# A change to a kernel

A Trainium2 kernel in raw Bass. Each change is traced through the code before it is run; then its result is given, and at the end why.

## The inputs

From the reference program:

~~~python
D_MODEL = 2048
BATCH = 1
SEQ = 256
DEPTH = 2
N_HEADS_MLA = 8
QK_NOPE_DIM = 128
QK_ROPE_DIM = 64
V_HEAD_DIM = 128
Q_LORA_RANK = 512
KV_LORA_RANK = 256
D_MLA = N_HEADS_MLA * V_HEAD_DIM
ROPE_THETA = 10000.0
Q_BLOCK = 128
POOL_WINDOWS = (2, 4, 8, 16)
N_POOL_GROUPS = 4
POOL_GROUP_DIM = 128
D_POOL = N_POOL_GROUPS * POOL_GROUP_DIM
N_CONV_HEADS = 4
CONV_HEAD_DIM = 128
D_CONV = N_CONV_HEADS * CONV_HEAD_DIM
CONV_WIDTH = 3
D_MIX = D_MLA + D_POOL + D_CONV
SPLIT_SIZES = (Q_LORA_RANK, KV_LORA_RANK, QK_ROPE_DIM, D_MLA, D_POOL, D_POOL, D_CONV, D_CONV, D_CONV, D_CONV)
D_IN_PROJ = sum(SPLIT_SIZES)
LN_EPS = 1e-5
RMS_EPS = 1e-6
DEEPNORM_ALPHA = (2 * DEPTH) ** 0.25
DEEPNORM_BETA = (8 * DEPTH) ** -0.25
DEPTH_2 = 1
HEAD_DIM = D_MODEL // 16
FOX_HEADS = 6
SWA_HEADS = 6
SWA_KV_HEADS = 2
MEM_HEADS = 4
MEM_LEN = 256
WINDOW = 128
D_FF = 5632
EPS = 1e-6
NEG_INF = -1e30
FOX_W = FOX_HEADS * HEAD_DIM
SWA_Q_W = SWA_HEADS * HEAD_DIM
MEM_W = MEM_HEADS * HEAD_DIM
def setup_inputs(seed=0):
    out = dict(first_inputs(seed))
    for name, value in second_inputs(seed + 1).items():
        if name != "x":
            out[name + "_2"] = value
    return out
def setup_inputs(seed=0):
    import zlib
    import numpy as np
    out = dict(_drawn_inputs(seed))
    spreads = {}
    factors = {'emb_ln_g': 4.604,
     'emb_ln_b': 4.037,
     'q_norm_g': 8.0,
     'kv_norm_g': 8.0,
     'pool_scale': 3.94,
     'b_out': 18.048,
     'ln_g': 3.582,
     'ln_b': 2.944,
     'ffn1_norm_2': 6.46,
     'mix_norm_2': 6.278,
     'mem_norm_2': 8.0,
     'fox_q_gain_2': 8.0,
     'fox_k_gain_2': 8.0,
     'swa_q_gain_2': 8.0,
     'swa_k_gain_2': 8.0,
     'swa_sinks_2': 31.352,
     'mem_q_gain_2': 8.0,
     'mem_k_gain_2': 8.0,
     'ffn2_norm_2': 7.394}
    for name, (base, spread) in spreads.items():
        noise = np.random.default_rng([zlib.crc32(name.encode()), seed]).standard_normal(out[name].shape)
        drawn = base * np.exp(spread * noise) if base else spread * noise
        out[name] = __import__('jax').numpy.asarray(drawn.astype(out[name].dtype))
    for name, factor in factors.items():
        out[name] = (out[name] * factor).astype(out[name].dtype)
    return out
~~~

## The kernel

This version passes the check below. Parts that the changes do not touch are left out, as marked.

~~~python
from contextlib import ExitStack
import numpy as np
import concourse.bass as bass
from concourse import mybir
F32 = mybir.dt.float32
F32R = mybir.dt.float32r
I32 = mybir.dt.int32
ALU = mybir.AluOpType
ACT = mybir.ActivationFunctionType
AX = mybir.AxisListType
P = 128
D = 2048
S = 256
KT = D // P
TB = S // P
DEPTH = 2
HEADS = 8
ROPE = 64
QLAT, KVLAT = 512, 256
KQ, KKV = QLAT // P, KVLAT // P
GROUPS = 4
WINDOWS = (2, 4, 8, 16)
FOX, SWA, SWA_KV, MEM = 6, 6, 2, 4
SWA_WINDOW = 128
FF = 5632
FT = FF // P
CHUNKS = 2
CT = FT // CHUNKS
HALF = CT // 2
LN_EPS, RMS_EPS = 1e-5, 1e-6
ALPHA = (2 * DEPTH) ** 0.25
MLA_SCALE = (128 + ROPE) ** -0.5
HEAD_SCALE = 128 ** -0.5
NEG = -1e30
FAR = 1e32
INV_2PI = float(1 / (2 * np.pi))
MAGIC = 1.5 * 2.0 ** 23
PI_A = 6.28125
PI_B = float(np.float32(np.round((2 * np.pi - PI_A) * 2 ** 20) / 2 ** 20))
PI_C = float(2 * np.pi - PI_A - PI_B)
PI_IN = float(np.nextafter(np.float32(np.pi), np.float32(0)))
COLUMNS, AT = [], {}
def _column(name, width):
    AT[name] = (sum(w for _, w in COLUMNS), width)
    COLUMNS.append((name, width))
# ... lines 46 to 53 left out
NPAR = sum(w for _, w in COLUMNS)
class Region:
    def __init__(self, name, slabs, pieces, tiles, groups):
        self.name, self.n, self.pieces, self.tiles, self.groups = name, slabs, pieces, tiles, groups
        self.blocks = sum(pieces)
def plan():
    regions = [Region("mem_k", 4, (8, 8), 4, 2), Region("mem_v", 4, (8, 8), TB, 2)]
# ... lines 61 to 66 left out
    for part in (1, 2):
# ... lines 68 to 70 left out
        for c in range(CHUNKS):
            regions += [Region(f"up{part}{c}", 2 * CT, (8, 8), 2 * CT, 2),
                        Region(f"down{part}{c}", 2 * KT, (6, 5), KT, 2)]
    s = t = g = pairs = 0
    used = {}
    for r in regions:
        r.s0, r.t0, r.g0 = s, t, g
        s, t, g = s + r.n, t + r.tiles, g + r.n * r.groups
        r.kind = next((k for n, k in (("up", "tile"), ("down", "down"), ("uq", "uq"), ("uk", "uk"), ("uv", "uv"),
                                      ("pool", "pool"), ("mem_v", "natural"), ("nat", "natural"))
                       if r.name.startswith(n)), "tile")
        r.layer = int(r.name[-1]) if r.name[-1].isdigit() else 0
# ... lines 83 to 88 left out
        used[r.array] = r.a0 + r.n
        r.looped = r.name.startswith(("up", "down"))
        r.first = 4 if r.name in ("up10", "up20") else 0
        if r.looped:
            assert r.s0 % 4 == 0 and r.t0 % 2 == 0
        r.pair0 = pairs
        if r.name.startswith("up"):
# ... lines 96 to 98 left out
REGIONS = plan()
REG = {r.name: r for r in REGIONS}
ORDER = [r.name for r in REGIONS]
SLABS = REGIONS[-1].s0 + REGIONS[-1].n
GROUPS_ALL = REGIONS[-1].g0 + REGIONS[-1].n * REGIONS[-1].groups
RAW = 4
SPLIT = 2
def region_of(s):
    return next(r for r in REGIONS if r.s0 <= s < r.s0 + r.n)
def released(s, piece):
    r = region_of(s)
    at = r.g0 + (s - r.s0) * r.groups
    if r.name[:2] == "uv" or piece == 1:
        return at + r.groups
    return at + {2: 1, 3: 1, 8: 4, 4: 2}[r.groups]
NORMS = ([("mem", False, True), ("emb", True, True)]
         + [(f"ln{layer}", True, layer < DEPTH - 1) for layer in range(DEPTH)]
         + [("ffn1", False, True), ("mix", False, True), ("ffn2", False, True)])
NORM = {}
for _i, (_n, _m, _s) in enumerate(NORMS):
    NORM[_n] = dict(i=_i, mean=_m, split=_s, means=sum(x[1] for x in NORMS[:_i]), splits=sum(x[2] for x in NORMS[:_i]))
MEM_STEPS = {("mem_k", 2): [("square", 0)], ("mem_k", 3): [("headnorm", 0)],
             ("mem_v", 0): [("square", 1)], ("mem_v", 1): [("headnorm", 1)]}
def layer_steps(layer):
    steps = {}
    def put(slot, *step):
        for name, first in (("in_a", 0), ("uq", 16), ("uk", 20), ("uv", 21), ("in_b", 23), ("pool", 47)):
            r = REG[f"{name}{layer}"]
            if first <= slot < first + r.n:
                steps.setdefault((r.name, slot - first), []).append(step)
# ... lines 129 to 145 left out
MLA_ALL = DEPTH * HEADS
FOX0, SWA0, MEM0 = 4, 10, 0
PAIRS = ["mem_q", "mem_q", "fox_k", "fox_q", "fox_k", "fox_q", "fox_k", "fox_q", "swa_k", "swa_q", "swa_q", "swa_q"]
def mix_steps():
    steps = {}
    def put(slot, *step):
        where = ("nat", slot) if slot < 8 else ("heads", slot - 8) if slot < 32 else ("after", slot - 32)
        steps.setdefault(where, []).append(step)
    def head(slot, n):
        put(slot, "scores", MLA_ALL + n)
        put(slot + 1, "turn", MLA_ALL + n)
        put(slot + 2, "mixv", MLA_ALL + n)
# ... lines 158 to 170 left out
def in_order(steps):
    rank = {"mixv": 0, "turn": 1, "silu": 2, "square": 3, "headnorm": 3}
    return {k: sorted(v, key=lambda x: rank.get(x[0], 4)) for k, v in steps.items()}
STEPS = dict(MEM_STEPS)
# ... lines 175 to 177 left out
STEPS = in_order(STEPS)
AFTER = max(k[1] for k in STEPS if k[0] == "after") + 1
def build(nc, t):
    with ExitStack() as ctx:
        cursor = [(nc.sbuf_base + 31) // 32 * 32]
        def at(name, shape, dt, offset=None):
            size = int(np.prod(shape[1:])) * 4
            if offset is None:
                offset = cursor[0]
                cursor[0] += (size + 31) // 32 * 32
            return nc.alloc_sbuf_tensor_at(name, shape, dt, offset=offset)
        raw = at("raw", [P, RAW, 16 * P], F32)
        high = at("high", [P, SPLIT, 16 * P], F32R)
        low = at("low", [P, SPLIT, 16 * P], F32R)
        xs = at("xs", [P, KT, 2 * S], F32R)
        x = at("x", [P, KT, S], F32)
# ... lines 194 to 197 left out
        KB = 1024
# ... lines 199 to 242 left out
        def bank(name, shape):
            return ctx.enter_context(nc.psum_tensor(name, shape, F32))
# ... lines 245 to 249 left out
        def sem(name):
            return ctx.enter_context(nc.semaphore(name))
        loaded = [sem(f"loaded{i}") for i in range(RAW)]
        highs = sem("highs")
        lows_a = sem("lows_a")
        lows_b = sem("lows_b")
# ... lines 256 to 281 left out
        def p_(name, i=0, n=1):
            o, w = AT[name]
            assert i + n <= w
            return par[:, o + i:o + i + n]
        ident = p_("ident", 0, P)
        ones = p_("ones", 0, P)
        def blocks_of(name):
            return p_(name, 0, TB * S).rearrange("p (b s) -> p b s", b=TB)
        upto, causal, dist = blocks_of("upto"), blocks_of("causal"), blocks_of("dist")
        def walk(eng, slot, between, chain=None):
            for name in ORDER:
                r = REG[name]
                between(name)
                if r.looped:
                    first = r.first
                    for k in range(first):
                        slot(r, k, None)
                    runs = (r.n - first) // 4 - 1
                    with eng.Fori(0, runs) as i:
                        if chain:
                            chain.enter(i, r)
                        for k in range(first, first + 4):
                            slot(r, k, i)
                        if chain:
                            chain.leave(runs, r)
                    for k in range(first + 4 * runs, r.n):
                        slot(r, k, None)
                else:
                    for k in range(r.n):
                        slot(r, k, None)
            between("end")
        def val(base, per, i):
            return base if i is None else i * per + base
        def following(r, k, i):
            if i is not None or k + 1 < r.n:
                return r, k + 1, i
            at_ = ORDER.index(r.name) + 1
            return (REG[ORDER[at_]], 0, None) if at_ < len(ORDER) else None
        def free_after(r, k, i, piece):
            if i is not None:
                return val(r.g0 + (k - 2) * r.groups + piece + 1, 4 * r.groups, i)
            s = r.s0 + k - SPLIT
            return released(s, piece) if s >= 0 else None
        def wait_slot_free(eng, r, k, i, piece):
            v = free_after(r, k, i, piece)
            if v is not None:
                eng.wait_ge(products, v)
        def steps_at(r, k, i):
            return STEPS.get((r.name, k), []) if i is None else []
        def after_steps(name):
            return [x for k in range(AFTER) for x in STEPS.get(("after", k), [])] if name == "mixout" else []
        def norms_before(name):
            return {"mem_k": ["mem"], "in_a0": ["emb"], "in_a1": ["ln0"], "up10": ["ln1", "ffn1"],
                    "nat": ["mix"], "up20": ["ffn2"]}.get(name, [])
        def mix_split(name):
            return {"out0": 0, "out1": 1, "mixout": 2}.get(name)
        def tiles_done(r, k, i):
            T = r.t0
            if r.kind == "tile":
                return [(k, 4, r.g0 + 2 * k + 2, 8)]
            if r.kind == "down":
                return [(k // 2, 2, r.g0 + 2 * k + 2, 8)] if k % 2 else []
            at_ = r.g0 + r.groups * k
            if r.kind == "uq":
                return [(3 * k + m, 0, at_ + 1 + m, 0) for m in range(3)]
            if r.kind in ("uk", "pool"):
                return [(m, 0, at_ + 1 + m, 0) for m in range(r.groups)]
            if r.kind == "uv":
                return [(TB * k + m, 0, at_ + 1 + m, 0) for m in range(TB)]
            return [(TB * (k // 4) + m, 0, at_ + 2, 0) for m in range(TB)] if k % 4 == 3 else []
        def natural_dest(r, tile):
            dest = {"mem_v": memv, "nat": v_nat}.get(r.name, v_mla)
            c = tile // TB
            return dest[:, tile % TB, 512 * c:512 * (c + 1)]
# ... lines 356 to 390 left out
        def blocks_seen(kind):
            return [(b, c) for b in range(TB) for c in range(TB) if kind == "mem" or c <= b]
        def pair_of(p):
            if p < 2:
                return memk[:, 2 * p:2 * p + 2, :], "mem_k"
            return feat[:, 2 * (p - 2):2 * (p - 2) + 2, :], PAIRS[p - 2]
        def pair_stored(p):
            return REG["mem_k"].t0 + 2 * p + 2 if p < 2 else REG["heads"].t0 + 2 * (p - 2) + 2
        def flat(a):
            return a.rearrange("p b s -> p (b s)")
        def norm_ready(name):
            return {"ffn1": (normed_t, KT * (NORM["ln1"]["i"] + 1)),
                    "mix": (stored, REG["nat"].t0), "ffn2": (stored, REG["up20"].t0), "mem": (mem_in, 16),
                    "emb": (x_in, 16), "ln0": (stored, REG["in_a1"].t0), "ln1": (stored, REG["up10"].t0)}[name]
        def gate_stored(n):
            layer, m = n // 16, n % 16
            if m < 8:
                return REG[f"in_a{layer}"].t0 + 8 + m + 1
            g, e = (m - 8) // 2, (m - 8) % 2
            return REG[f"in_b{layer}"].t0 + 6 * g + (4 if e == 0 else 6)
        block = ctx.enter_context(nc.Block())
        @block.sync
        def _(eng):
            eng.dma_start(memx[:, :, :], t["mem"]).then_inc(mem_in, 16)
            eng.dma_start(par[:, :], t["par"]).then_inc(par_in, 16)
            eng.dma_start(pos[:, :], t["positions"]).then_inc(pos_in, 16)
            def slot(r, k, i):
                s = r.s0 + k
                if i is not None or s >= RAW:
                    eng.wait_ge(lows_a, val(s - RAW + 1, 4, i))
                    eng.wait_ge(lows_b, val(s - RAW + 1, 4, i))
                eng.dma_start(raw[:, s % RAW, 0:r.blocks * P],
                              t[r.array][val(r.a0 + k, 4, i), :, :]).then_inc(loaded[s % RAW], 16)
                if r.name == "mem_k" and k == 3:
                    eng.dma_start(x[:, :, :], t["x"]).then_inc(x_in, 16)
                    eng.dma_start(wf[:, :], t["wf"]).then_inc(wf_in, 16)
            def between(name):
                if name == "end":
                    eng.wait_ge(stored, REGIONS[-1].t0 + REGIONS[-1].tiles)
                    eng.dma_start(t["out"], x[:, :, :]).then_inc(out_done, 16)
                    eng.wait_ge(out_done, 16)
            walk(eng, slot, between)
        @block.tensor
        def _(eng):
            def product(bank_, hi, lo, moving, start, stop):
                eng.matmul(bank_[:, :], hi, moving, start=start, stop=False)
                return eng.matmul(bank_[:, S:2 * S], lo, moving[:, 0:S], start=False, stop=stop)
            def product_natural(bank_, still, hi, lo, b, start, stop):
                xh, xl = still[:, b * P:(b + 1) * P], still[:, S + b * P:S + (b + 1) * P]
                eng.matmul(bank_[:, :], xh, hi, start=start, stop=False)
                eng.matmul(bank_[:, :], xl, hi, start=False, stop=False)
                return eng.matmul(bank_[:, :], xh, lo, start=False, stop=stop)
            def sum_over_features(out, tiles):
                for n, a in enumerate(tiles):
                    last = eng.matmul(out, ones, a, start=(n == 0), stop=(n == len(tiles) - 1))
                return last
            def slot(r, k, i):
                for step in steps_at(r, k, i):
                    do(*step)
                s = r.s0 + k
                pos_ = s % SPLIT
                def piece_ready(piece):
                    eng.wait_ge((lows_a, lows_b)[piece], val(s + 1, 4, i))
                def bank_free(tile, per):
                    if r.t0 + tile >= 2:
                        eng.wait_ge(stored, val(r.t0 + tile - 1, per, i))
                    return acc[(r.t0 + tile) % 2]
                def hl(b):
                    b += (8 - r.pieces[0]) * (b >= r.pieces[0])
                    return high[:, pos_, b * P:(b + 1) * P], low[:, pos_, b * P:(b + 1) * P]
                if r.kind == "tile":
                    a = bank_free(k, 4)
                    for b in range(KT):
                        if b % 8 == 0:
                            piece_ready(b // 8)
                        if k == 0 and mix_split(r.name) is not None and b % 4 == 0:
                            eng.wait_ge(mix_l, 4 * mix_split(r.name) + b // 4 + 1)
                        if k == 0 and norms_before(r.name):
                            eng.wait_ge(split_l, KT * NORM[norms_before(r.name)[-1]]["splits"] + b + 1)
                        last = product(a, *hl(b), xs[:, b, :], b == 0, b == KT - 1)
                        if b % 8 == 7:
                            last.then_inc(products, 1)
                elif r.kind == "down":
                    half = k % 2
                    eng.wait_ge(hidden_done, r.hidden0 + HALF * (half + 1))
                    a = bank_free(k // 2, 2) if not half else acc[(r.t0 + k // 2) % 2]
                    for b in range(HALF):
                        if b in (0, r.pieces[0]):
                            piece_ready(int(b > 0))
                        last = product(a, *hl(b), hidden[:, HALF * half + b, :], half == 0 and b == 0,
                                       half == 1 and b == HALF - 1)
                        if b in (r.pieces[0] - 1, HALF - 1):
                            last.then_inc(products, 1)
                elif r.kind in ("uq", "uk"):
                    eng.wait_ge(lat_ready, r.layer + 1)
                    per, src = (KQ, 0) if r.kind == "uq" else (KKV, KQ)
                    for m in range(r.groups):
                        a = bank_free(k * r.groups + m, 0)
                        for b in range(per):
                            if m * per + b in (0, r.pieces[0]):
                                piece_ready(int(m * per + b > 0))
                            last = product(a, *hl(m * per + b), lats[:, src + b, :], b == 0, b == per - 1)
                        last.then_inc(products, 1)
                elif r.kind == "pool":
                    piece_ready(0)
                    piece_ready(1)
                    for g in range(GROUPS):
                        a = bank_free(g, 0)
                        eng.wait_ge(pool_ready, GROUPS * r.layer + g + 1)
                        product(a, *hl(g), pooled[:, g, :], True, True).then_inc(products, 1)
                elif r.kind == "uv":
                    piece_ready(0)
                    piece_ready(1)
                    for b in range(TB):
                        a = bank_free(TB * k + b, 0)
                        for c in range(KKV):
                            w = slice(c * 8 * P, c * 8 * P + 512)
                            last = product_natural(a, lats[:, KQ + c, :], high[:, pos_, w], low[:, pos_, w], b,
                                                   c == 0, c == KKV - 1)
                        last.then_inc(products, 1)
                else:
                    if k == 0 and norms_before(r.name):
                        eng.wait_ge(split_l, KT * (NORM[norms_before(r.name)[-1]]["splits"] + 1))
                    for piece in range(2):
                        piece_ready(piece)
                        for b in range(TB):
                            tile = TB * (k // 4) + b
                            a = bank_free(tile, 0) if k % 4 == 0 and piece == 0 else acc[(r.t0 + tile) % 2]
                            for c in range(2 * piece, 2 * piece + 2):
                                w = slice(c * 512, (c + 1) * 512)
                                kt = 4 * (k % 4) + c
                                last = product_natural(a, xs[:, kt, :], high[:, pos_, w], low[:, pos_, w], b,
                                                       kt == 0, kt == KT - 1)
                        last.then_inc(products, 1)
            def do(kind, *a):
                if kind == "lat_scale":
                    eng.wait_ge(lat_sq_done, a[0] + 1)
                    sum_over_features(sums[:, 0:S], [lat_sq[:, n, :] for n in range(KQ)])
                    sum_over_features(sums[:, S:2 * S], [lat_sq[:, n, :] for n in range(KQ, KQ + KKV)])\
                        .then_inc(lat_sums, 1)
                elif kind == "headnorm":
                    p = a[0]
                    eng.wait_ge(pair_sq, p + 1)
                    if p:
                        eng.wait_ge(pair_var, p)
                    if p == 2:
                        eng.wait_ge(decay_done, FOX)
                    eng.matmul(sums[:, :], ones, scale_a[:, :], start=True, stop=True).then_inc(pair_sum, 1)
                elif kind == "forget":
                    eng.wait_ge(split_l, KT * (NORM["mix"]["splits"] + 1))
                    eng.wait_ge(wf_split, 1)
                    for b in range(TB):
                        out_ = sums[:, 8 * b:8 * b + FOX]
                        for kt in range(KT):
                            xh, xl = xs[:, kt, b * P:(b + 1) * P], xs[:, kt, S + b * P:S + (b + 1) * P]
                            eng.matmul(out_, xh, wfh[:, kt, :], start=(kt == 0), stop=False)
                            eng.matmul(out_, xl, wfh[:, kt, :], start=False, stop=False)
                            last = eng.matmul(out_, xh, wfl[:, kt, :], start=False, stop=(kt == KT - 1))
                    last.then_inc(logits, 1)
                elif kind == "decay":
                    h = a[0]
                    eng.wait_ge(logf, 1)
                    if h == 0:
                        for b in range(TB):
                            for c in range(TB):
                                last = eng.matmul(sums[:, 8 * b:8 * b + FOX], upto[:, c, b * P:(b + 1) * P],
                                                  fz[:, 0, c, :], start=(c == 0), stop=(c == TB - 1))
                        last.then_inc(cum_sum, 1)
                        eng.wait_ge(cum_done, 1)
                    else:
                        eng.wait_ge(decay_done, h)
                    for c in range(TB):
                        last = eng.matmul(sums[:, 0:S], lf_rows[:, h, c, :], upto[:, c, :],
                                          start=(c == 0), stop=(c == TB - 1))
                    last.then_inc(decay_sum, 1)
                elif kind == "scores":
                    n = a[0]
                    what, h, qk, _, _ = head_spec(n)
                    if n >= 2:
                        eng.wait_ge(shifted, n - 1)
                    if what == "mla":
                        layer = n // HEADS
                        eng.wait_ge(stored, REG[f"in_b{layer}"].t0)
                        eng.wait_ge(roped, 2 * layer + 2)
                    else:
                        eng.wait_ge(stored, REG["heads"].t0)
                        p = {"mem": h // 2, "fox": 3 + 2 * (h // 2), "swa": 9 + h // 2}[what]
                        eng.wait_ge(pair_done, 2 + p + 1)
                    for b in range(TB):
                        for m, (qc, kc) in enumerate(qk):
                            last = eng.matmul(score[n % 2][:, b, :], qc[:, b * P:(b + 1) * P], kc,
                                              start=(m == 0), stop=(m == len(qk) - 1))
                    last.then_inc(scores_done, 1)
                elif kind == "turn":
                    n = a[0]
                    eng.wait_ge(probs, 2 * n + 2)
                    if n:
                        eng.wait_ge(turned_s, n)
                    for b, c in blocks_seen(head_spec(n)[0]):
                        last = eng.transpose(turn_ps[:, c, b * P:(b + 1) * P], prob[:, n % 2, b, c * P:(c + 1) * P], ident)
                    last.then_inc(turns, 1)
                elif kind == "mixv":
                    n = a[0]
                    what, _, _, v, _ = head_spec(n)
                    eng.wait_ge(turned_s, n + 1)
                    if n:
                        eng.wait_ge(head_out, n)
                    o_ = 0 if what == "mem" else P
                    eng.matmul(head_ps[:, 0:S], v[0], turned[:, 0, :], start=True, stop=False)
                    eng.matmul(head_ps[:, o_:S], v[1], turned[:, 1, o_:S], start=False, stop=True).then_inc(mixed, 1)
            def norm(name):
                c = NORM[name]
                if c["mean"]:
                    eng.wait_ge(*norm_ready(name))
                    if name == "emb":
                        eng.wait_ge(pair_var, 2)
                    sum_over_features(sums[:, 0:S], [x[:, kt, :] for kt in range(KT)]).then_inc(mean_sum, 1)
                for kt in range(KT):
                    if kt % 4 == 0:
                        eng.wait_ge(squares, 4 * c["i"] + kt // 4 + 1)
                    last = eng.matmul(sums[:, S:2 * S], ones, square[:, kt, :], start=(kt == 0), stop=(kt == KT - 1))
                last.then_inc(sumsq, 1)
            def between(name):
                if name == "mem_k":
                    eng.wait_ge(par_in, 16)
                for step in after_steps(name):
                    do(*step)
                for n in norms_before(name):
                    norm(n)
            walk(eng, slot, between)
        @block.scalar
        def _(eng):
            def split_high(r, k, i):
                s = r.s0 + k
                eng.wait_ge(loaded[s % RAW], val(16 * (s // RAW + 1), 16, i))
                for piece, n in enumerate(r.pieces):
                    wait_slot_free(eng, r, k, i, piece)
                    at_ = piece * r.pieces[0] * P
                    eng.activation(high[:, s % SPLIT, piece * 8 * P:(8 * piece + n) * P],
                                   raw[:, s % RAW, at_:at_ + n * P], ACT.Copy).then_inc(highs, 1)
            def slot(r, k, i):
                nxt = following(r, k, i)
                if nxt:
                    split_high(*nxt)
                for step in steps_at(r, k, i):
                    do(*step)
                for tile, per, prod_, pper in tiles_done(r, k, i):
                    T = r.t0 + tile
                    eng.wait_ge(products, val(prod_, pper, i))
                    if r.kind in ("natural", "uv"):
                        eng.activation(natural_dest(r, tile)[:, 0:S], acc[T % 2][:, 0:S], ACT.Copy)\
                            .then_inc(low_ready, 1)
                        continue
                    if T >= 2:
                        eng.wait_ge(stored, val(T - 1, per, i))
                    eng.activation(lowsum[:, T % 2, :], acc[T % 2][:, S:2 * S], ACT.Copy,
                                   scale=0.5 if r.kind == "down" else 1.0).then_inc(low_ready, 1)
                    if r.name[:2] == "up" and k % 2 == 0:
                        pair = r.pair0 + k // 2
                        eng.wait_ge(stored, val(T + 1, per, i))
                        if i is not None or pair:
                            eng.wait_ge(hidden_done, val(pair, 2, i))
                        eng.activation(silu_g[:, :], gate[:, :], ACT.Silu).then_inc(silu_done, 1)
            def do(kind, *a):
                if kind == "lat_square":
                    eng.wait_ge(stored, REG[f"in_a{a[0]}"].t0 + KQ + KKV)
                    eng.activation(lat_sq[:, :, :], lat[:, 0:KQ + KKV, :], ACT.Square).then_inc(lat_sq_done, 1)
                elif kind == "lat_scale":
                    eng.wait_ge(lat_var, a[0] + 1)
                    eng.activation(scale_b[:, :], scale_a[:, :], ACT.Sqrt).then_inc(lat_root, 1)
                elif kind == "silu":
                    n, dest = a
                    eng.wait_ge(stored, gate_stored(n))
                    if n:
                        eng.wait_ge(gated, n)
                    eng.activation(up[:, :], mix[:, dest, :], ACT.Exp, scale=-1.0).then_inc(gate_exp, 1)
                elif kind == "square":
                    p = a[0]
                    eng.wait_ge(stored, pair_stored(p))
                    if p:
                        eng.wait_ge(pair_done, p)
                    eng.activation(scale_a[:, :], flat(pair_of(p)[0]), ACT.Square).then_inc(pair_sq, 1)
                elif kind == "headnorm":
                    p = a[0]
                    eng.wait_ge(pair_var, p + 1)
                    eng.activation(scale_a[:, :], scale_b[:, :], ACT.Ln).then_inc(pair_ln, 1)
                    eng.wait_ge(pair_ln, p + 1)
                    eng.activation(scale_a[:, :], scale_a[:, :], ACT.Exp, scale=-0.5).then_inc(pair_exp, 1)
                elif kind == "forget":
                    eng.wait_ge(logit_in, 1)
                    eng.activation(fz[:, 2, :, :], fz[:, 1, :, :], ACT.Exp).then_inc(soft_exp, 1)
                    eng.wait_ge(soft_exp, 1)
                    eng.activation(fz[:, 3, :, :], fz[:, 2, :, :], ACT.Ln, bias=1.0).then_inc(soft_ln, 1)
                elif kind == "scores":
                    n = a[0]
                    what, h, _, _, _ = head_spec(n)
                    eng.wait_ge(negmax, n + 1)
                    for b in range(TB):
                        eng.activation(prob[:, n % 2, b, :], prob[:, n % 2, b, :], ACT.Exp,
                                       bias=stat[:, n % 2, b:b + 1], accum_out=stat[:, n % 2, 2 + b:3 + b])\
                            .then_inc(exps, 1)
                    if what == "swa":
                        eng.activation(stat[:, n % 2, 4:6], stat[:, n % 2, 0:2], ACT.Exp, bias=p_("sinks", h))\
                            .then_inc(sink_exp, 1)
                elif kind == "turn":
                    n = a[0]
                    eng.wait_ge(turns, n + 1)
                    if n:
                        eng.wait_ge(mixed, n)
                    if head_spec(n)[0] == "mem":
                        eng.activation(flat(turned[:, :, :]), flat(turn_ps[:, :, :]), ACT.Copy).then_inc(turned_s, 1)
                    else:
                        eng.activation(turned[:, 0, :], turn_ps[:, 0, :], ACT.Copy)
                        eng.activation(turned[:, 1, P:S], turn_ps[:, 1, P:S], ACT.Copy).then_inc(turned_s, 1)
            def norm(name):
                c = NORM[name]
                src = memx if name == "mem" else normed if c["mean"] else x
                y = x if c["mean"] else normed
                if not c["mean"]:
                    eng.wait_ge(*norm_ready(name))
                for n in range(4):
                    if c["mean"]:
                        eng.wait_ge(centered, 4 * c["means"] + n + 1)
                    eng.activation(square[:, 4 * n:4 * n + 4, :], src[:, 4 * n:4 * n + 4, :], ACT.Square)\
                        .then_inc(squares, 1)
                eng.wait_ge(variance, c["i"] + 1)
                eng.activation(scale_b[:, 0:S], scale_a[:, 0:S], ACT.Sqrt).then_inc(root, 1)
                if c["split"]:
                    for kt in range(KT):
                        eng.wait_ge(normed_t, KT * c["i"] + kt + 1)
                        eng.activation(xs[:, kt, 0:S], y[:, kt, :], ACT.Copy).then_inc(split_h, 1)
            def between(name):
                if name == "mem_k":
                    eng.wait_ge(par_in, 16)
                    split_high(REG[name], 0, None)
                    eng.wait_ge(angles, 1)
                    eng.activation(sin[:, :], ang[:, 0, :], ACT.Sin)
                    eng.activation(cos[:, :], ang[:, 1, :], ACT.Sin).then_inc(tables, 1)
                for step in after_steps(name):
                    do(*step)
                if mix_split(name) is not None:
                    n = mix_split(name)
                    if n < DEPTH:
                        eng.wait_ge(head_out, HEADS * (n + 1))
                        eng.wait_ge(mix_final, n + 1)
                    else:
                        eng.wait_ge(head_out, MLA_ALL + FOX + SWA + MEM)
                    eng.wait_ge(products, REG[name].g0)
                    for c in range(4):
                        eng.activation(xs[:, 4 * c:4 * c + 4, 0:S], mix[:, 4 * c:4 * c + 4, :], ACT.Copy)\
                            .then_inc(mix_h, 1)
                for n in norms_before(name):
                    norm(n)
            walk(eng, slot, between)
        @block.vector
        def _(eng):
            chain = Chain(eng, dve_order)
            step_ = chain.step
            def split_low(r, k, i):
                s = r.s0 + k
                w = slice(8 * P, (8 + r.pieces[1]) * P)
                eng.wait_ge(highs, val(2 * s + 2, 8, i))
                eng.tensor_tensor(low[:, s % SPLIT, w], raw[:, s % RAW, r.pieces[0] * P:r.blocks * P], high[:, s % SPLIT, w].bitcast(F32),
                                  ALU.subtract).then_inc(lows_b, 1)
            def slot(r, k, i):
                nxt = following(r, k, i)
                if nxt:
                    split_low(*nxt)
                for step in steps_at(r, k, i):
                    do(*step)
                for tile, per, prod_, pper in tiles_done(r, k, i):
                    store(r, k, i, tile, per)
            def store(r, k, i, tile, per):
                T = r.t0 + tile
                first, second = acc[T % 2][:, 0:S], lowsum[:, T % 2, :]
                eng.wait_ge(low_ready, val(T + 1, per, i))
                def done(ins, and_wait=False):
                    ins.then_inc(stored, 1)
                    if and_wait:
                        eng.wait_ge(stored, val(T + 1, per, i))
                if r.kind in ("natural", "uv"):
                    done(eng.tensor_copy(natural_dest(r, tile)[:, S:2 * S], acc[T % 2][:, S:2 * S]))
                elif r.name[:2] == "up":
                    if k % 2 == 0:
                        done(eng.tensor_tensor(gate[:, :], first, second, ALU.add))
                        return
                    hid = val(k // 2, 2, i)
                    done(eng.tensor_tensor(up[:, :], first, second, ALU.add), True)
                    eng.wait_ge(silu_done, val(r.pair0 + k // 2 + 1, 2, i))
                    step_(eng.tensor_tensor(hidden[:, hid, 0:S], silu_g[:, :], up[:, :], ALU.mult))
                    step_(eng.tensor_tensor(prod[:, :], silu_g[:, :], up[:, :], ALU.mult))
                    eng.tensor_tensor(hidden[:, hid, S:2 * S], prod[:, :], hidden[:, hid, 0:S].bitcast(F32),
                                      ALU.subtract).then_inc(hidden_done, 1)
                    eng.wait_ge(hidden_done, val(r.pair0 + k // 2 + 1, 2, i))
                elif r.kind == "down":
                    xt = x[:, val(tile, per, i), :]
                    step_(eng.scalar_tensor_tensor(out=xt, in0=first, scalar=0.5, in1=xt, op0=ALU.mult, op1=ALU.add))
                    done(eng.tensor_tensor(xt, xt, second, ALU.add))
                elif r.name[:3] == "out":
                    xt = x[:, tile, :]
                    step_(eng.scalar_tensor_tensor(out=xt, in0=xt, scalar=ALPHA, in1=first, op0=ALU.mult, op1=ALU.add))
                    done(eng.scalar_tensor_tensor(out=xt, in0=second, scalar=p_("b_out", KT * r.layer + tile), in1=xt,
                                                  op0=ALU.add, op1=ALU.add))
                elif r.name == "mixout":
                    xt = x[:, tile, :]
                    step_(eng.tensor_tensor(xt, first, xt, ALU.add))
                    done(eng.tensor_tensor(xt, xt, second, ALU.add))
                elif r.kind == "pool":
                    done(eng.tensor_tensor(gate[:, :], first, second, ALU.add), True)
                    ins = eng.scalar_tensor_tensor(out=mix[:, 8 + tile, :], in0=gate[:, :],
                                                   scalar=p_("pool_s", GROUPS * r.layer + tile),
                                                   in1=mix[:, 8 + tile, :], op0=ALU.mult, op1=ALU.mult)
                    if tile == GROUPS - 1:
                        ins.then_inc(mix_final, 1)
                    else:
                        step_(ins)
                else:
                    done(eng.tensor_tensor(tile_dest(r, tile), first, second, ALU.add))
            def rotate(x1, x2, c, s_, tmp, out1, out2, last):
                step_(eng.tensor_tensor(tmp[0], x1, c, ALU.mult))
                step_(eng.tensor_tensor(tmp[1], x2, s_, ALU.mult))
                step_(eng.tensor_tensor(tmp[2], x2, c, ALU.mult))
                step_(eng.tensor_tensor(tmp[3], x1, s_, ALU.mult))
                step_(eng.tensor_tensor(out1, tmp[0], tmp[1], ALU.subtract))
                eng.tensor_tensor(out2, tmp[2], tmp[3], ALU.add).then_inc(roped, 1)
                eng.wait_ge(roped, last)
            def do(kind, *a):
                if kind == "lat_scale":
                    layer = a[0]
                    eng.wait_ge(lat_sums, layer + 1)
                    step_(eng.tensor_scalar(scale_a[:, 0:S], sums[:, 0:S], 1.0 / QLAT, RMS_EPS, ALU.mult, ALU.add))
                    eng.tensor_scalar(scale_a[:, S:2 * S], sums[:, S:2 * S], 1.0 / KVLAT, RMS_EPS, ALU.mult, ALU.add)\
                        .then_inc(lat_var, 1)
                    eng.wait_ge(lat_root, layer + 1)
                    step_(eng.reciprocal(scale_a[:, :], scale_b[:, :]))
                    for n in range(KQ + KKV):
                        g, o_ = (p_("q_g", KQ * layer + n), 0) if n < KQ else (p_("kv_g", KKV * layer + n - KQ), S)
                        step_(eng.scalar_tensor_tensor(out=lat[:, n, :], in0=lat[:, n, :], scalar=g,
                                                       in1=scale_a[:, o_:o_ + S], op0=ALU.mult, op1=ALU.mult))
                elif kind == "lat_split":
                    n = KQ + KKV
                    step_(eng.tensor_copy(lats[:, :, 0:S], lat[:, 0:n, :]))
                    eng.tensor_tensor(lats[:, :, S:2 * S], lat[:, 0:n, :], lats[:, :, 0:S].bitcast(F32), ALU.subtract)\
                        .then_inc(lat_ready, 1)
                elif kind == "rope_k":
                    layer = a[0]
                    eng.wait_ge(tables, 1)
                    eng.wait_ge(stored, REG[f"in_a{layer}"].t0 + 8)
                    rotate(lat[:, 6, :], lat[:, 7, :], cos[:, :], sin[:, :], [rope_u[:, n, :] for n in range(4)],
                           kr[:, 0, :], kr[:, 1, :], 2 * layer + 1)
                elif kind == "rope_q":
                    layer = a[0]
                    wide = [tt[:, :].unsqueeze(1).to_broadcast([P, 2, S]) for tt in (cos, sin)]
                    eng.wait_ge(stored, REG[f"uk{layer}"].t0)
                    rotate(q[:, 8:10, :], q[:, 10:12, :], *wide, [rope_t[:, n, :, :] for n in range(4)],
                           q[:, 8:10, :], q[:, 10:12, :], 2 * layer + 2)
                elif kind == "silu":
                    n, dest = a
                    eng.wait_ge(gate_exp, n + 1)
                    step_(eng.tensor_scalar(prod[:, :], up[:, :], 1.0, None, ALU.add))
                    step_(eng.reciprocal(gate[:, :], prod[:, :]))
                    eng.tensor_tensor(mix[:, dest, :], mix[:, dest, :], gate[:, :], ALU.mult).then_inc(gated, 1)
                    eng.wait_ge(gated, n + 1)
                elif kind == "conv":
                    layer, g = a
                    def tap(w):
                        return p_("conv", (3 * layer + w) * GROUPS + g)
                    eng.wait_ge(stored, REG[f"in_b{layer}"].t0 + 6 * g + 3)
                    u, y = branch[:, 4, :], branch[:, 5, :]
                    step_(eng.tensor_tensor(u, branch[:, 0, :], branch[:, 1, :], ALU.mult))
                    step_(eng.tensor_scalar(y, u, tap(2), None, ALU.mult))
                    for back in (1, 2):
                        step_(eng.scalar_tensor_tensor(out=y[:, back:S], in0=u[:, 0:S - back], scalar=tap(2 - back),
                                                       in1=y[:, back:S], op0=ALU.mult, op1=ALU.add))
                    step_(eng.tensor_tensor(y, y, branch[:, 2, :], ALU.mult))
                    step_(eng.tensor_tensor(mix[:, 12 + g, :], mix[:, 12 + g, :], y, ALU.mult))
                elif kind == "pool":
                    layer, g = a
                    w = WINDOWS[g]
                    src = branch[:, 3, :]
                    eng.wait_ge(stored, REG[f"in_b{layer}"].t0 + 6 * g + 5)
                    cur, back, n = src, 1, 0
                    while back < w:
                        nxt = branch[:, 6 + n % 2, :]
                        step_(eng.tensor_tensor(nxt[:, back:S], cur[:, back:S], cur[:, 0:S - back], ALU.add))
                        step_(eng.tensor_copy(nxt[:, 0:back], cur[:, 0:back]))
                        cur, back, n = nxt, back * 2, n + 1
                    y = branch[:, 6 + n % 2, :]
                    step_(eng.scalar_tensor_tensor(out=y[:, w:S], in0=cur[:, w:S], scalar=1.0 / w, in1=src[:, w:S],
# ... lines 880 to 1015 left out
            def between(name):
                if name == "mem_k":
                    split_low(REG[name], 0, None)
                    rope_angles()
                    for g in ("fox_q", "swa_q", "mem_q"):
                        step_(eng.tensor_scalar(p_(g), p_(g), HEAD_SCALE, None, ALU.mult))
                    step_(eng.tensor_scalar(neg_sink[:, :], p_("sinks", 0, SWA), -1.0, None, ALU.mult))
                if name == "in_a0":
                    eng.wait_ge(wf_in, 16)
                    flat_h = wfh[:, :, :].rearrange("p k f -> p (k f)")
                    step_(eng.tensor_copy(flat_h, wf[:, :]))
                    eng.tensor_tensor(wfl[:, :, :].rearrange("p k f -> p (k f)"), wf[:, :], flat_h.bitcast(F32),
                                      ALU.subtract).then_inc(wf_split, 1)
                for step in after_steps(name):
                    do(*step)
                if mix_split(name) is not None:
                    n = mix_split(name)
                    for c in range(4):
                        eng.wait_ge(mix_h, 4 * n + c + 1)
                        w = slice(4 * c, 4 * c + 4)
                        eng.tensor_tensor(xs[:, w, S:2 * S], mix[:, w, :], xs[:, w, 0:S].bitcast(F32), ALU.subtract)\
                            .then_inc(mix_l, 1)
                for n in norms_before(name):
                    norm(n)
            walk(eng, slot, between, chain)
        @block.gpsimd
        def _(eng):
            def split_low(r, k, i):
                s = r.s0 + k
                w = slice(0, r.pieces[0] * P)
                eng.wait_ge(highs, val(2 * s + 1, 8, i))
                eng.tensor_tensor(low[:, s % SPLIT, w], raw[:, s % RAW, w], high[:, s % SPLIT, w].bitcast(F32),
                                  ALU.subtract).then_inc(lows_a, 1)
            def slot(r, k, i):
                nxt = following(r, k, i)
                if nxt:
                    split_low(*nxt)
            def between(name):
                if name == "mem_k":
                    split_low(REG[name], 0, None)
                for n in norms_before(name):
                    c = NORM[n]
                    y = x if c["mean"] else normed
                    for kt in range(KT if c["split"] else 0):
                        eng.wait_ge(split_h, KT * c["splits"] + kt + 1)
                        eng.tensor_tensor(xs[:, kt, S:2 * S], y[:, kt, :], xs[:, kt, 0:S].bitcast(F32), ALU.subtract)\
                            .then_inc(split_l, 1)
            walk(eng, slot, between)
class Chain:
    def __init__(self, eng, sem):
        self.eng, self.sem, self.n, self.i, self.per = eng, sem, 0, None, 0
    def enter(self, i, r):
        self.i, self.per, self.start = i, 4 if r.kind == "tile" else 2, self.n
    def leave(self, runs, r):
        assert self.n - self.start == self.per, (r.name, self.n - self.start)
        self.n, self.i = self.start + runs * self.per, None
    def step(self, ins):
        ins.then_inc(self.sem, 1)
        self.n += 1
        self.eng.wait_ge(self.sem, self.n if self.i is None else self.i * self.per + self.n)
def _tiles(w, columns=None):
    w = w if columns is None else w[:, columns]
    k, n = w.shape
    return np.ascontiguousarray(w.reshape(k // P, P, n // P, P).transpose(2, 1, 0, 3)).reshape(n // P, P, k)
def _rows(w, per, width):
    k, n = w.shape
    a = w.reshape(k // P // per, per, P, n // width, width).transpose(3, 0, 2, 1, 4)
    return np.ascontiguousarray(a).reshape(-1, P, per * width)
def _cols(v):
    return np.asarray(v).reshape(-1, P).T
def _all(v):
    return np.broadcast_to(np.asarray(v).reshape(1, -1), (P, np.size(v)))
def layout(inp):
# ... lines 1089 to 1109 left out
    for part in ("1", "2"):
        up = np.stack([_tiles(a[f"ffn{part}_{n}_2"][0]) for n in ("gate", "up")], 1)
        out["w_up" + part] = up.reshape(2 * FT, P, D)
        down = a[f"ffn{part}_down_2"][0].reshape(CHUNKS, 2, HALF, P, KT, P).transpose(0, 4, 1, 3, 2, 5)
        out["w_down" + part] = np.ascontiguousarray(down).reshape(CHUNKS * KT * 2, P, HALF * P)
    w = a["w_in_2"][0]
    cuts = np.cumsum([0, FOX * P, FOX * P, FOX * P, FOX, SWA * P, SWA_KV * P, SWA_KV * P, MEM * P])
# ... lines 1117 to 1149 left out
def kernel(**inputs):
    import concourse.bacc as bacc
    from concourse.bass_utils import run_bass_kernel_spmd
    arrays = layout(inputs)
    nc = bacc.Bacc("TRN2", target_bir_lowering=False, num_devices=1, dynamic_dma_scratch_size=1024)
    t = {n: nc.dram_tensor(n + "_dram", v.shape, mybir.dt.from_np(v.dtype), kind="ExternalInput").ap()
         for n, v in arrays.items()}
    t["out"] = nc.dram_tensor("out_dram", (P, KT, S), F32, kind="ExternalOutput").ap()
    build(nc, t)
    r = run_bass_kernel_spmd(nc, [{n + "_dram": v for n, v in arrays.items()}], core_ids=[0])
    out = np.asarray(r.results[0]["out_dram"])
    return np.ascontiguousarray(out.transpose(2, 1, 0)).reshape(1, S, D)
~~~

## The check

Each version is built for the chip and then run in the instruction-level simulator with its race detector on. The run must end, and the outputs must be finite and agree with the reference within bounds. A version can fail by a data race, a semaphore race, a deadlock, NaN or inf, wrong values, a read of memory that it has not written, or a refusal by the build. The simulator fills memory that was never written with NaN and refuses most reads of bytes that still belong to an earlier tile.

## Change 1, to the kernel above

~~~diff
--- before.py
+++ after.py
@@ -620,20 +620,22 @@
             walk(eng, slot, between)
         @block.scalar
         def _(eng):
-            def split_high(r, k, i):
+            def split_high(piece, r, k, i):
                 s = r.s0 + k
+                n, at_ = r.pieces[piece], piece * r.pieces[0] * P
                 eng.wait_ge(loaded[s % RAW], val(16 * (s // RAW + 1), 16, i))
-                for piece, n in enumerate(r.pieces):
-                    wait_slot_free(eng, r, k, i, piece)
-                    at_ = piece * r.pieces[0] * P
-                    eng.activation(high[:, s % SPLIT, piece * 8 * P:(8 * piece + n) * P],
-                                   raw[:, s % RAW, at_:at_ + n * P], ACT.Copy).then_inc(highs, 1)
+                wait_slot_free(eng, r, k, i, piece)
+                eng.activation(high[:, s % SPLIT, piece * 8 * P:(8 * piece + n) * P],
+                               raw[:, s % RAW, at_:at_ + n * P], ACT.Copy).then_inc(highs, 1)
             def slot(r, k, i):
                 nxt = following(r, k, i)
                 if nxt:
-                    split_high(*nxt)
+                    split_high(1, *nxt)
                 for step in steps_at(r, k, i):
                     do(*step)
+                nxt = nxt and following(*nxt)
+                if nxt:
+                    split_high(0, *nxt)
                 for tile, per, prod_, pper in tiles_done(r, k, i):
                     T = r.t0 + tile
                     eng.wait_ge(products, val(prod_, pper, i))
@@ -722,7 +724,9 @@
             def between(name):
                 if name == "mem_k":
                     eng.wait_ge(par_in, 16)
-                    split_high(REG[name], 0, None)
+                    split_high(0, REG[name], 0, None)
+                    split_high(1, REG[name], 0, None)
+                    split_high(0, REG[name], 1, None)
                     eng.wait_ge(angles, 1)
                     eng.activation(sin[:, :], ang[:, 0, :], ACT.Sin)
                     eng.activation(cos[:, :], ang[:, 1, :], ACT.Sin).then_inc(tables, 1)
~~~

### Trace

1. The diff, hunk by hunk.
   - `split_high(piece, r, k, i)` now does one piece: one wait on `loaded[s % RAW]`, one `wait_slot_free` on `products`, one ACT copy `raw` to `high`, one increment of `highs`.
   - ScalarE `slot`: piece 1 of slot s+1 comes first, then the steps, then piece 0 of slot s+2, then the `tiles_done` evacuations (`acc`, `lowsum`, `low_ready`).
   - ScalarE `between("mem_k")`: pieces 0 and 1 of slot 0 and piece 0 of slot 1 come before the Sin tables.

2. Order of `highs`. GpSimd waits for 2s+1 before piece 0, and VectorE for 2s+2 before piece 1. The prologue issues (0,p0), (0,p1), (1,p0), giving 1, 2, 3. Slot 0 issues (1,p1), (2,p0), giving 4, 5. Slot 1 issues (2,p1), (3,p0), giving 6, 7. The sequence of increments is what it was, so every wait still names its own piece. At the last slot `following` returns None. At the last slot but one, `nxt` is the last slot, and `nxt and following(*nxt)` gives None. Total 2·SLABS; nothing is lost.

3. Does the prologue touch unloaded bytes? (1,p0) waits `loaded[1]` at 16 and SyncE issues slots 0 to 3 with no wait. `free_after` gives s = -1 there, None, correct for an unused half of `high`. Closed.

4. Loop indices. Inside `Fori`, `following` twice gives (r, k+2, i), at most k = first+5. `free_after` then yields `r.g0 + k*groups + piece + 1` with step 8, and `loaded` yields 16·(s//4+1) with step 16. For `up10`, first = 4: slot 3 (i None) has issued (5,p0); trip 0 at k = 4 issues (5,p1), (6,p0), and k = 7 issues (8,p1), (9,p0). The next trip opens at its k = 4, slot 8, with (9,p1). The join is contiguous. With first = 0 the previous region's last slot issues (slot 0,p1)? No: see step 5.

5. Correction: the last slot of the region before a looped one takes nxt = (next region, 0, None), so it issues piece 0 of that region's slot 1 and piece 1 of its slot 0; slot 0's piece 0 came one slot earlier. The loop's k = 0 then does (1,p1), (2,p0). The sequence holds.

6. Is `high` overwritten while read? Piece 0 of s+2 overwrites piece 0 of s. The wait is `released(s, 0)`, a count that TensorE reaches only after its products with that piece. Those products followed `lows_a` ≥ s+1, so GpSimd's read of it is over too. Closed.

7. The new position adds a fresh question: in slot s ScalarE now waits on TensorE's progress inside slot s itself, before evacuating anything of slot s. Formerly, slot s waited only for `released(s-1, ·)`. Can TensorE reach `released(s, 0)` without an evacuation from slot s?
   - `tile` (2 groups): the count is at+1, the first half of one tile. `bank_free` wants `stored` ≥ T-1, tile T-2, evacuated in slot s-2 or s-1. Reachable.
   - `down`: at+1, one half-piece; `hidden_done` comes from earlier `up` slots. Reachable.
   - `natural`: at+1; banks are taken only at k % 4 == 0, and both earlier tiles are evacuated in earlier slots. Reachable.
   - `uq` (3 groups): at+1, first product only. Reachable as far as banks go.
   - `pool` (4 groups): at+2, two products into the two `acc` banks, both free from earlier slots. Reachable.
   - `uv` (2 groups): `released` gives at+groups, two tiles, two banks. Reachable.
   - `uk`: next step.

8. `uk` region. Its constructor line is left out (`plan` is partly printed). The printed facts fix it: `layer_steps` starts `uk` at 20 and `uv` at 21, one slot; `tiles_done` lists `range(r.groups)` tiles; each takes per = KKV = 2 blocks. The table `{2: 1, 3: 1, 8: 4, 4: 2}` has an entry 8. The other kinds take 2, 3 or 4, and HEADS = 8 key tiles in one slot need 16 blocks, so `uk` has 8 groups.
   Let g be its g0, T its t0. In `uk0`, `slot` on ScalarE calls `following` to `uv0` slot 0, then to `uv0` slot 1 (21, 22 precede `in_b` at 23). `split_high(0, uv0, 1, None)` asks `released(s0(uk0), 0)` = g + 4.

9. TensorE in that slot, by hand.
   - m = 0: `bank_free` waits `stored` ≥ T-1; product gives `products` = g+1.
   - m = 1: `stored` ≥ T; the previous `uq` tile was evacuated by ScalarE in its own earlier slot; `products` = g+2.
   - m = 2: `stored` ≥ T+1, so tile T itself must be stored.
   - m = 3 would bring g+4.
   Who stores tile T? VectorE's `store` waits `low_ready` ≥ T+1. That increment is ScalarE's `activation(lowsum...)` in `tiles_done` of the same `uk0` slot, now issued after the wait for `products` ≥ g+4. Only TensorE increments `products`, and it stands at g+2. ScalarE's queue is strict FIFO per the Trainium skill's TensorE page, so the evacuation cannot overtake the blocked copy.

10. Could anything break the ring? VectorE does no `low_ready` increments; GpSimd and SyncE do not touch `stored` or `low_ready`. The alternative `split_high` argument values do not help: the piece-0 wait is the full 4. The old code waited for `released(uk0, ·)` only from slot `uv0` 0, after all eight evacuations, so it was sound there.

11. Is an earlier failure possible? Steps of the slot still precede the new copy, so TensorE's scheduled steps find their ScalarE partners. Norm work in `between` follows slots whose piece waits step 7 shows reachable. The exact slots of the layer's steps are left out. No race appears before layer 0's `uk0`, as waits accompany each moved copy.

12. Weighing. The cycle of steps 8 and 9 is forced by counts and needs no particular timing: ScalarE waits for `products` g+4, TensorE for `stored` T+1, VectorE for `low_ready` T+1. It is met in layer 0, before any output. The forecast is a hang, with the only softness being the group count inferred for `uk`.

Verdict before the run: it deadlocks (chance of passing: 3 in 100).

### Result

The version deadlocked.

~~~text
DeadlockException: Deadlock detected!
simulate(): machine quiescent with 46 timeline(s) still parked — deadlock:
  core 0 I-11181: parked on SemWait { wait: SyncWait { sync_type: semaphore, id: 107, ant_name: Some("products"), wait_mode: sem_ge_imm, wait_value: Some(64), wait_reg: None }, receive_overhead_ns: 8 }
  core 0 I-14620: parked on SemWait { wait: SyncWait { sync_type: semaphore, id: 108, ant_name: Some("low_ready"), wait_mode: sem_ge_imm, wait_value: Some(35), wait_reg: None }, receive_overhead_ns: 7 }
  core 0 I-17740: parked on SemWait { wait: SyncWait { sync_type: semaphore, id: 104, ant_name: Some("highs"), wait_mode: sem_ge_imm, wait_value: Some(61), wait_reg: None }, receive_overhead_ns: 35 }
[cut]
~~~

## Trying a fix

Steps 8 and 9 found it. ScalarE's `products` 64 is g+4 with g = 60; VectorE's `low_ready` 35 is T+1 with T = 34; GpSimd's `highs` 61 is piece 0 of slot 30, `uv0` slot 1. The message is cut before TensorE's line.

~~~diff
--- before.py
+++ after.py
@@ -635,5 +635,5 @@
                     do(*step)
                 nxt = nxt and following(*nxt)
-                if nxt:
+                if nxt and r.kind != "uk":
                     split_high(0, *nxt)
                 for tile, per, prod_, pper in tiles_done(r, k, i):
@@ -654,4 +654,6 @@
                             eng.wait_ge(hidden_done, val(pair, 2, i))
                         eng.activation(silu_g[:, :], gate[:, :], ACT.Silu).then_inc(silu_done, 1)
+                if nxt and r.kind == "uk":
+                    split_high(0, *nxt)
             def do(kind, *a):
                 if kind == "lat_square":
~~~

In a `uk` slot all eight evacuations now precede the copy, so `products` has passed g+4 when it is asked for. The order of `highs` stays the same, and no other kind needs more than two banks before its piece-0 count. Both layers are covered. The remaining risk is a fault hidden behind the first one, in the loops or in left-out steps; the waits traced there look sound. Chance of passing: 88 in 100.

The patched version passed the check.

The run confirms that moving the copy behind the evacuations in the two `uk` slots removes the deadlock; the patched version was not run on a chip. It cures the fault. It gives up the early copy there: piece 0 of `uv` slot 1 again stands right before its piece 1, as before the change. By the counts of step 9 it could also stand inside the `tiles_done` loop, after the second `uk` evacuation; that form was not run.

## Why change 1 failed

With two `acc` banks, TensorE can finish two tiles in a slot without an evacuation from that slot. ScalarE may wait for no more than that before it evacuates; `bank_free` and the `released` table set both counts. Before the change, the wait stood in the next slot, behind every `uk` evacuation. A chip would hang too, since ScalarE's queue is strict FIFO by the Trainium skill's TensorE page (not run).

The trace in hindsight. The forecast was right, and by the true cause; steps 8 and 9 decided it.

Three side remarks are false. Step 4 answers "(slot 0,p1)? No", but the previous region's last slot does issue piece 1 of slot 0, as step 5 itself goes on to say. Step 10 says "GpSimd and SyncE do not touch `stored`", but SyncE runs `eng.wait_ge(stored, ...)` at the end; it only never increments it. Step 7 places the evacuation of tile T-2 for a `tile` slot "in slot s-2 or s-1", but after a `down` region, which finishes a tile only every second slot, it is in slot s-3; that is still earlier, so the wait stays reachable. None of the three changes the ring.

Step 8 inferred 8 groups for `uk` with its constructor line left out; the message's `products` count supports the wait for g+4 that follows from it. The values g = 60 and T = 34 used before the patch also rest on region lines that are left out; the slots in `layer_steps` and the counts in `tiles_done` give them (24 slots of 2 groups and 4 of 3; 4 + 2 + 16 + 12 tiles), and the message agrees. Step 11 rested partly on left-out step slots; the hang in layer 0's `uk0` agrees with it, and the patched version's pass shows no second fault behind it in this check.

To carry over. When a wait on a consumer's progress moves ahead of an evacuation on an in-order engine, count for each region kind how far the consumer can go with the banks already free. A slot with more tiles than accumulators, here eight against two, can need that very evacuation.
